# A change to a kernel

A Trainium2 kernel in raw Bass. Each change is traced through the code before it is run; then its result is given, and at the end why.

## The inputs

From the reference program:

~~~python
D_MODEL = 1024
BATCH = 1
SEQ = 512
DEPTH = 1
EPS = 1e-6
NEG_INF = -1e30
FORCE_SCORE = 1e4
N_BRANCH = 3
GMLP_WIDTH = 1024
GMLP_GROUPS = 4
GMLP_GROUP_DIM = GMLP_WIDTH // GMLP_GROUPS
GMLP_CHUNK = 128
NSA_HEADS = 16
NSA_KV_GROUPS = 4
NSA_HEAD_DIM = 64
NSA_HPG = NSA_HEADS // NSA_KV_GROUPS
NSA_Q_WIDTH = NSA_HEADS * NSA_HEAD_DIM
NSA_KV_WIDTH = NSA_KV_GROUPS * NSA_HEAD_DIM
CMP_BLOCK = 32
CMP_STRIDE = 16
CMP_HIDDEN = 256
SEL_BLOCK = 64
SEL_TOP_N = 16
WINDOW = 512
NSA_Q_CHUNK = 64
RNN_WIDTH = 1024
RNN_HEADS = 16
RNN_HEAD_DIM = RNN_WIDTH // RNN_HEADS
CONV_WIDTH = 4
LRU_C = 8.0
D_FF = -(-8 * D_MODEL // (3 * 256)) * 256
IN_SPLITS = (GMLP_WIDTH, GMLP_WIDTH, NSA_Q_WIDTH, 6 * NSA_KV_WIDTH, N_BRANCH * NSA_HEADS, RNN_WIDTH, RNN_WIDTH, N_BRANCH * D_MODEL)
D_IN = sum(IN_SPLITS)
DEPTH_2 = 2
ATT_PATTERNS = ((128, 1), (512, 4), (2048, 16))
N_ATT_GROUPS = 3
ATT_HEADS_PER_GROUP = 4
ATT_HEAD_DIM = 128
ATT_OUT = ATT_HEADS_PER_GROUP * ATT_HEAD_DIM
def setup_inputs(seed=0):
    out = dict(first_inputs(seed))
    for name, value in second_inputs(seed + 1).items():
        if name != "x":
            out[name + "_2"] = value
    return out
def setup_inputs(seed=0):
    import zlib
    import numpy as np
    out = dict(_drawn_inputs(seed))
    spreads = {}
    factors = {'gmlp_ln_g': 2.895,
     'gmlp_ln_b': 3.111,
     'nsa_pe_k': 8.0,
     'rnn_ba': 6.623,
     'rnn_bx': 4.555,
     'norm_w_2': 8.0,
     'b_ada_2': 8.0,
     'ret_gn_w_2': 8.0,
     'final_norm_w_2': 5.71}
    for name, (base, spread) in spreads.items():
        noise = np.random.default_rng([zlib.crc32(name.encode()), seed]).standard_normal(out[name].shape)
        drawn = base * np.exp(spread * noise) if base else spread * noise
        out[name] = __import__('jax').numpy.asarray(drawn.astype(out[name].dtype))
    for name, factor in factors.items():
        out[name] = (out[name] * factor).astype(out[name].dtype)
    return out
~~~

## The kernel

This version passes the check below. Parts that the changes do not touch are left out, as marked.

~~~python
import numpy as np
import concourse.bass as bass
from concourse import mybir
from contextlib import ExitStack
S = 512
D = 1024
KT = D // 128
TT = S // 128
D_FF = 2816
FT = D_FF // 128
EPS = 1e-6
NEG = -1e30
# ... lines 13 to 28 left out
ALL = slice(0, 512)
HALF = (slice(0, 256), slice(256, 512))
SC = 128 ** -0.5
class Signal:
    counting = True
    def __init__(self, sem, step=1):
        self.sem, self.step, self.n, self.at = sem, step, 0, {}
    def __call__(self, *key):
        return self.named(key)
    def named(self, *keys):
        self.n += self.step
        for key in keys:
            assert self.at.setdefault(key, self.n) == self.n, key
        return self.sem, self.step
    def by(self, *key):
        return self, self.at.get(key, 0) if Signal.counting else self.at[key]
    def now(self):
        return self, self.n
class Counted:
    def then_inc(self, sem, step):
        return self
    def wait_ge(self, sem, value):
        pass
# ... lines 52 to 56 left out
def flat(points):
    for p in points:
# ... lines 59 to 62 left out
        elif p is not None:
            yield p
def f(ap):
    return ap.bitcast(F32)
def each(t):
    return [t[:, k, :] for k in range(t.shape[1])]
def by_half(*tiles):
    return [[t[:, c] for t in tiles] for c in HALF]
# ... lines 71 to 89 left out
class Banks:
    def __init__(self, which, held):
        self.which, self.held, self.turn = which, held, 0
    def take(self):
        while True:
# ... lines 95 to 98 left out
    def past(self, others):
        while self.which[self.turn % len(self.which)] in others:
            self.turn += 1
class Norm:
    def __init__(self, name, sqs, acc, before=None, by="dve"):
        self.name, self.sqs, self.acc, self.before, self.by = name, sqs, acc, before, by
        self.summed, self.freed, self.tail = {0: None, 1: None}, {}, {0: [], 1: []}
        self.direct = [KT - 1, KT - 1]
class Split:
    def __init__(self, hi, lo, kt):
        self.hi, self.lo, self.kt = hi, lo, kt
        self.h, self.l = [(None, None)] * kt, [(None, None)] * kt
        self.spent, self.spent_k = None, {}
    def spent_at(self, k):
        return self.spent_k.get(k, self.spent)
# ... lines 114 to 117 left out
def program(nc, A, out):
# ... lines 119 to 121 left out
    def signal(name, step=1):
        signals.append(Signal(ctx.enter_context(nc.semaphore(name)), step))
# ... lines 124 to 145 left out
    Hhi = at("Hhi", 40, [128, KT, 512], F32R)
    Hlo = at("Hlo", 56, [128, KT, 512], F32R)
# ... lines 148 to 202 left out
    FF = at("FF", R0, [128, FT, 512])
    Flo = at("Flo", R0, [128, FT, 512], F32R)
    Fhi = at("Fhi", R0 + 44, [128, FT, 512], F32R)
# ... lines 206 to 303 left out
    act_pair, dve_pair, pool_pair = signal("act_pair"), signal("dve_pair"), signal("pool_pair")
    block_done = signal("block_done")
    pool_norm, pool_nsa, pool_att, pool_ret = signal("pool_norm"), signal("pool_nsa"), signal("pool_att"), signal("pool_ret")
    class Order:
        def __init__(self, e):
            self.e, self.passed = e, {}
        def wait_ge(self, *points):
            for s, value in flat(points):
                if self.passed.get(s, 0) < value:
                    self.e.wait_ge(s.sem, value)
                    self.passed[s] = value
# ... lines 315 to 326 left out
        twice = cmp_qk = cmp_softmax = cmp_weights = cmp_turn = qk = least = exps = weights = turn = high_part = low_part = nothing
        times = cmp_times = out_high = out_add = out_split = merge_gate = merge_b = merge_y = merge_branch = merge_split = nothing
        ada_begin = ada_row = ada_end = o_evac = o_times = x_add = raw_evac = ffn_gate = ffn_up = first_gated = nothing
        angle_begin = angle_turns = angle_part = angle_end = nothing
        to_queries = to_keys = rows_split = near_split = v_copy = v_turn = silu2 = att_qk = att_qk_dilated = att_least = att_exps = nothing
        att_join = att_weights = att_turn = att_times_near = att_times_dilated = att_apart = att_add = att_out = nothing
        rotate_first = rotate_second = rotate_split = ret_qk = ret_decay = ret_av = ret_stats = ret_aggr = ret_turn = nothing
        pair_round = pair_sum = pair_rest = blocks_apart = blocks_round = blocks_rest = block_sums = nothing
        first_copy = second_copy = gate_first = between = up_second = gate_second = block_gate = f_high = f_low = nothing
        att_split = ret_split = proj_gate = proj_att = proj_ret = x_out = weighted = final = nothing
        def stream(self):
            self.src = [(A[x], i) for x in ("wa", "wb") for i in range(A[x].shape[0])]
# ... lines 339 to 345 stand in the diff
            for x in more[name]:
                self.slot_free[x], self.stays[x] = list(points), True
                self.free.append(x)
            return more[name]
        def retire(self, slots):
            for x in slots:
                self.stays[x] = False
            self.free = [x for x in self.free if self.stays[x]]
        def gone(self, slots):
            assert not any(self.slot[s] in slots for s in range(self.t // 8, self.sent))
            return [self.slot_free[x] for x in slots]
        def send(self, most=8):
            while self.sent < len(self.src) and self.free and most:
                most -= 1
# ... lines 360 to 366 stand in the diff
                    self.rest_weights(self.cut, self.slot[self.cut], k, n, by)
                self.parts[self.cut], self.rested[self.cut] = n, dve_rest if by == "dve" else w_rest
                self.cut += 1
        def pump(self):
            self.cut_to(min(self.old - 1, self.cut + 1))
            self.send()
            self.old = self.sent
        def tile(self, calm=False):
            s, k = divmod(self.t, 8)
            if k == 0 and calm:
                self.cut_to(s)
            elif k == 0:
                self.pump()
                self.cut_to(s)
                for gen in list(self.beside):
                    if next(gen, None) is None:
                        self.beside.remove(gen)
            self.t += 1
            first = k - k % self.parts[s]
            return Tile(s, k, self.slot[s], w_rounded.by(s, first), self.rested[s].by(s, first))
        def whole(self):
            tile = self.tile()
            self.t += 7
            n = self.parts[tile.s]
            return tile.s, tile.x, [[w_rounded.by(tile.s, k), self.rested[tile.s].by(tile.s, k)] for k in range(0, 8, n)]
# ... lines 392 to 396 left out
        def later(self, gen):
            self.back.append([gen, 0])
            return self.back[-1]
        def tick(self, n=1):
            for _ in range(n):
                for task in list(self.back):
                    task[1] -= 1
                    while task[1] <= 0:
                        try:
                            task[1] += next(task[0])
# ... lines 407 to 409 left out
        def finish(self, task):
            if task in self.back:
                for _ in task[0]:
# ... lines 413 to 417 left out
        def product(self, X, key, evac, kt=KT, singly=False):
            b = self.main.take()
            for k in range(kt):
# ... lines 421 to 427 left out
                if ends:
                    X.spent = sums.by(*key, 0)
                    self.freed[b] = evac(banks[b][:, :], sums.by(*key, 0), ALL)
                yield 1
        def product_t(self, X, key, width, spots, evac, tokens=lambda x, t: x[:, 128 * t:128 * t + 128]):
# ... lines 433 to 435 left out
            for k in range(KT):
                if k % per == 0:
                    s, slab, ready = self.whole()
                    hi, lo = (x[:, :, :].rearrange("p k n -> p (k n)") for x in (slab.hi, slab.lo))
                cols = slice(width * (k % per), width * (k % per) + width)
                for t, (b, c) in enumerate(spots):
# ... lines 442 to 450 left out
                    if t == most and k == KT - 1:
                        X.spent = sums.by(*key, t)
# ... lines 453 to 456 left out
        def halves(self, parts, before=None, after=None, deep=1, cuts={}, calm=False):
            kept, over = {}, 0
            for h, c in enumerate(HALF):
                for n0 in range(0, len(parts), deep):
                    group = range(n0, min(n0 + deep, len(parts)))
                    if h == 0 and deep > 1:
                        for n in group:
                            for k in parts[n][1]:
# ... lines 465 to 467 left out
                    if h and deep > 1 and n0 == 0:
                        self.cut_to(self.cut + 1)
                    bank = [open_[h] if open_ else self.wide.take() for _, _, _, _, open_ in parts[n0:n0 + deep]]
                    for x, k in enumerate(parts[n0][1]):
                        for n in group:
                            X, ks, key, evac, open_ = parts[n]
# ... lines 474 to 478 left out
                            if h and tile.ends:
# ... lines 480 to 483 left out
                                if over in cuts:
                                    self.cut_to(self.cut, 4, cuts[over])
                            if (x * len(group) + n) % 2:
                                yield 1
                            if ends:
                                X.spent = sums.by(*key, c.start)
# ... lines 490 to 492 left out
        def norm_add(self, N, k, x, x_ready, c, scale=1., by=None):
# ... lines 494 to 501 left out
            self.square(q, x, key, scale, by, [x_ready, [N.freed.get((i, h)) for h in hs], N.before])
# ... lines 503 to 516 left out
        def norm_end(self, N, c, gap=1):
            h = c.start // 256
            b = self.wide.take()
            parts = [(N.acc, N.summed[h])] + [(N.sqs[i], done) for i, done in N.tail[h]]
            self.row_sums(N, h, banks[b][:, 0:2], parts, self.freed[b])
# ... lines 522 to 535 left out
        def normed(self, c, N, x_ready, hs, scale, shift, H_free, *before, by=None, pauses={}, odds=(4, 6)):
            gone = [None] * len(hs)
            h = c.start // 256
            def rest(k, odd):
# ... lines 540 to 543 left out
                self.H.h[k] = tuple(act_norm.by("h", N.name, k, i) if i <= h else None for i in range(2))
                old = self.H.l[k]
                self.H.l[k] = (done, None) if h == 0 else (old[0], done)
# ... lines 547 to 561 left out
        def raw_input(self, h):
            if h == 0:
                self.cut_to(0, 4, "dve")
# ... lines 565 to 568 left out
            if h == 0:
                self.cut_to(1, 4, "dve")
        def squares(self, h):
            c = HALF[h]
# ... lines 573 to 575 left out
        def begin(self, h):
            c, N = HALF[h], self.first
            yield 17 if h else 9
            for n in self.norm_end(N, c, 4):
                if h == 0:
                    self.cut_to(2, 4, "dve")
                    self.squares(1)
                    self.cut_to(3)
# ... lines 584 to 590 left out
            else:
                self.cut_to(5)
# ... lines 593 to 608 left out
        def evac_cmp(self, x, i):
            def evac(o, done, c):
                h = 0 if c == HALF[0] else 1
# ... lines 612 to 660 left out
        def recurrence(self):
            self.rec_start(0)
            for n in range(KT + 1):
                if n + 1 < KT:
                    while not self.gated[n + 1]:
# ... lines 666 to 679 left out
        def evac_k(self, gp, br):
            def evac(o, done, c):
# ... lines 682 to 690 left out
                self.later(split())
                return [dve_kqv.by("k", gp, br, 1)]
            return evac
        def evac_q(self, j):
            def evac(o, done, c):
# ... lines 696 to 701 left out
                if 3 < j < KT - 1:
                    self.later(rest())
                else:
                    for _ in rest():
# ... lines 706 to 720 left out
        def groups(self, gp):
            for br in range(2):
                yield from self.product(self.H, ("k", gp, br), self.evac_k(gp, br))
                if gp == 0:
                    yield from self.rnn_gates(6 + br)
            b = [self.main.take(), self.spots.pop(0)] if gp else [self.spots.pop(0) for _ in range(TT)]
            yield from self.product_t(self.H, ("v", gp), 256 if gp else 304,
# ... lines 728 to 730 left out
            for j in range(4 * gp, 4 * gp + 4):
                yield from self.product(self.H, ("q", j), self.evac_q(j))
# ... lines 733 to 748 left out
        def gmlp(self):
# ... lines 750 to 763 left out
            for n in range(KT):
# ... lines 765 to 769 left out
                if n % 2:
                    while not self.u_there[n]:
# ... lines 772 to 814 left out
        def scores(self, u):
# ... lines 816 to 819 left out
            had, last = [], []
            def least():
# ... lines 822 to 825 left out
                last.append(n)
            for n in range(4):
# ... lines 828 to 830 left out
                if last:
                    self.exps(u, last.pop(0))
# ... lines 833 to 835 left out
            while had or last:
                if had:
                    least()
                self.exps(u, last.pop(0))
# ... lines 840 to 849 left out
        def valued_(self, u, s, k):
            gp, i, pp, odd = SUBS[u]
            while ("pt", u, s) not in self.split_there:
# ... lines 853 to 861 left out
            while ("ct", v) not in self.split_there:
# ... lines 863 to 879 left out
        def values(self):
            last = []
            for u, (gp, i, pp, odd) in enumerate(SUBS):
                if odd == 0:
                    self.cmp_turned(gp, i, pp)
                for s in range(i + 1):
                    last.append(self.turned(u, s))
                    if len(last) > 2:
                        self.valued_(*last.pop(0))
                    yield 1
            for x in last:
                self.valued_(*x)
            while self.soon:
# ... lines 893 to 898 left out
        def branch_gates(self):
            for n in range(KT):
                yield from self.product(self.H, ("gb", n), self.evac_gb(n))
        def weave(self, *parts):
            most = max(n for _, n in parts)
            for r in range(most):
                for g, n in parts:
                    for _ in range((r + 1) * n // most - r * n // most):
                        self.go_on()
                        if next(g, None) is not None and g is self.filler:
                            self.tick()
        def drain(self, g):
            for _ in g:
# ... lines 912 to 960 left out
        def two_norms(self, h, name, dst, o_ready, N1, N2, x_ready, hs, scale, shift, H_free, *before):
            c = HALF[h]
# ... lines 963 to 970 left out
        def both(self, first_parts, next_parts, chain, name, cuts, *slots_free):
# ... lines 972 to 978 left out
            H_free = self.H.spent
            def before(h):
# ... lines 981 to 983 left out
                while self.emitted < 4:
                    tasks[0][1] = next(tasks[0][0])
            self.emitted = 0
            self.run(self.halves(first_parts, after=lambda h: tasks.append(self.later(chain(h, H_free))), cuts=cuts))
# ... lines 988 to 1005 left out
        def turned_to(self, L, hh, g, *points):
            def evac(o, done, c):
# ... lines 1008 to 1019 left out
                if g == 2:
                    self.turns.append(self.later(turn(self.to_turn)))
# ... lines 1022 to 1030 left out
        def dilated_values(self, L, hh, H, free):
            for g in (1, 2):
                self.run(self.product(H, ("bv", L, hh, g), self.turned_to(L, hh, g, free)))
# ... lines 1034 to 1038 left out
        def attend(self, L, hh):
            i2 = hh % 2
            last = []
            for n, ns in enumerate(((0, 1), (2, 3), (4,), (5,), (6,), (7,))):
# ... lines 1043 to 1049 left out
                for m in last:
                    self.att_exps(L, hh, m)
                last = []
                for m in ns:
                    self.att_least(L, hh, m, b, m == ns[0], self.p_free[i2])
                    last.append(m)
# ... lines 1056 to 1058 left out
            for m in last:
# ... lines 1060 to 1072 left out
            for x in range(4):
# ... lines 1074 to 1076 left out
                if x == 1:
# ... lines 1078 to 1081 left out
                    self.freed[obs[0]] = [act_att.by("apart", L, hh)]
# ... lines 1083 to 1093 left out
        def evac_turn(self, L, r, what, t, places, *points):
            def evac(o, done, c):
# ... lines 1096 to 1102 left out
                def parts():
# ... lines 1104 to 1107 left out
                self.turns.append(self.later(parts()))
# ... lines 1109 to 1167 left out
        def last(self, h, N):
            c = HALF[h]
# ... lines 1170 to 1175 left out
        def walk(self):
# ... lines 1177 to 1190 left out
            H = self.H = Split(each(Hhi), each(Hlo), KT)
# ... lines 1192 to 1200 left out
            t_half = [self.later(self.begin(h)) for h in range(2)]
# ... lines 1202 to 1205 left out
            self.extend("fifth", G.spent)
# ... lines 1207 to 1209 left out
            t_cmp = self.later(self.compress())
            self.gated = [False] * KT
            for j in range(KT):
                if j == 2:
                    t_soft = self.later(self.softplus())
                self.run(self.product(H, ("conv", j), self.evac_conv(j)))
# ... lines 1216 to 1219 left out
            t_rnn = self.later(self.recurrence())
# ... lines 1221 to 1223 left out
            for j in range(KT):
                self.run(self.product(H, ("rg", j), self.evac_rg(j)))
            self.u_there = [False] * KT
            self.load_gmlp()
            for i in range(2):
                self.run(self.product_t(H, ("vt", i), 512, [(b, 0) for b in ((2, 3, 4, 5), self.main.which)[i]], self.evac_vt(i)))
            t_gmlp = self.later(self.gmlp())
# ... lines 1231 to 1233 left out
            for j in range(KT):
# ... lines 1235 to 1238 left out
                self.run(self.product(H, ("u", j), self.evac_u(j)))
# ... lines 1240 to 1242 left out
            self.Y_h, self.Y_l = [[] for _ in range(KT)], [[] for _ in range(KT)]
            self.filler = self.groups(1)
            worth = self.values()
            for u in range(len(SUBS) + 2):
# ... lines 1247 to 1250 left out
                parts = [(self.filler, 8 if 16 <= u < 18 else (4, 4, 3, 3)[u // 4] if u < 16 else 4)]
                if u < len(SUBS):
                    gp, i, pp, odd = SUBS[u]
                    parts.append((self.scores(u), 8))
                    if pp == 0 and odd == 0 and u != 16:
                        parts.append((self.cmp_scores(gp, i), 5))
                if u >= 2:
                    parts.append((worth, SUBS[u - 2][1] + 1))
                self.weave(*parts)
# ... lines 1260 to 1267 left out
            self.beside.append(t_mod)
# ... lines 1269 to 1271 left out
            for br in range(2):
# ... lines 1273 to 1277 left out
                for n in range(KT):
                    self.run(self.product(H, ("g", br, n), self.evac_g(br, n)))
# ... lines 1280 to 1282 left out
            for _ in t_mod:
                pass
            self.beside.clear()
# ... lines 1286 to 1290 left out
            evac = self.evac_o("O", O, n_post, 0, o_ready, y_split)
            for n in range(3):
                self.run(self.product(MS, ("o", n), evac(n)))
            norm_done = self.both(
                [(MS, range(KT), ("o", n), evac(n), None) for n in range(3, KT)],
                [(H, range(KT), ("raw", i, x), (lambda o, done, c, i=i, x=x: self.raw(i, x, o, done, c)), None) for i, x in ((0, 0), (0, 1), (1, 0), (1, 1), (2, 0))],
                lambda h, H_free: self.two_norms(h, "O", O, o_ready, n_post, n_pre, x_ready, hu[h], lambda k: P("g_pre_ffn", k), None, H_free, x_again),
                "f", {2: "dve", 3: "dve"}, Y.spent)
            norm_done += [H.h[KT - 1][1], H.l[KT - 1][1]]
            F = Split(each(Fhi), each(Flo), FT)
            for i in range(2):
                self.first_gated(i)
# ... lines 1303 to 1315 stand in the diff
                    self.run(self.product(H, ("fg", n), self.evac_gate(n, norm_done)))
                if n == BLOCKS[0] - 1:
                    t_first = self.later(self.prepare(BLOCKS[0]))
                self.run(self.product(H, ("fu", n), self.evac_up(n, norm_done)))
            F.h = [(act_ffn.by("f", n),) * 2 for n in range(FT)]
            F.l = [(dve_ffn.by("f", n),) * 2 for n in range(FT)]
            f_done = dve_ffn.by("f", FT - 1)
# ... lines 1323 to 1333 stand in the diff
                pass
            self.beside.clear()
            open_ = [self.wide.take(), self.wide.take()]
            def opened():
                for k in range(4):
                    tile = self.tile()
                    for h, c in enumerate(HALF):
                        names = [("slab", tile.s)] * (h and tile.ends)
                        self.tile_sums(banks[open_[h]][:, 0:256], tile, F, k, c, k == 0, False, self.freed[open_[h]], names)
                    if tile.ends:
                        self.slab_done(tile.s)
                    yield 1
            self.run(opened())
            x_parts = [(F, range(4, FT), ("o2", 6), evac(6), open_), (F, range(FT), ("o2", 7), evac(7), None)]
            x_free = [act_ffn.by("f", FT - 1), f_done, dve_mod.by("g4", 1)]
            def x_chain(h, H_free, o_ready=o_ready, x_ready=x_ready):
                return self.two_norms(h, "O2", O2, o_ready, n_ffn, n_b, x_ready, hb[h],
                                      lambda k: s1[:, 0, k:k + 1], lambda k: mod[:, 0, k:k + 1], H_free, dve_mod.by("g4", 0))
            layer_free = lambda: [F.spent]
            for L in range(2):
                x_ready, x_parts, x_chain, x_free, layer_free = self.layer(L, H, x_ready, x_parts, x_chain, x_free, layer_free)
            self.pump()
            self.ready_sqrt()
            self.wide.past(self.main.which)
            tasks = []
            self.run(self.halves(x_parts, after=lambda h: tasks.append(self.later(x_chain(h, None)))))
            for t in tasks:
                self.finish(t)
            self.wait_stores()
# ... lines 1363 to 1375 stand in the diff
            s = self.cut
            assert s in self.pairs and s + 1 < self.sent
            self.cut += 2
            G, U = self.slot[s], self.slot[s + 1]
            self.pair_round(n, "G", G.hi[:, :, :], G.raw[:, :, :], G.come.by(s))
            for x in range(3):
                self.pair_sum(n, x, G, U, [G.come.by(s), U.come.by(s + 1)])
            self.pair_rest(n, "G0", G.lo[:, 0:4, :], G.raw[:, 0:4, :], G.hi[:, 0:4, :], dve_pair.by("sum", n, 2))
            self.pair_round(n, "U", U.hi[:, :, :], U.raw[:, :, :], dve_pair.by("sum", n, 1))
            yield 4
            self.pair_sum(n, 3, G, U, None)
            self.pair_rest(n, "G1", G.lo[:, 4:8, :], G.raw[:, 4:8, :], G.hi[:, 4:8, :], dve_pair.by("sum", n, 3))
            yield 1
            self.pair_round(n, "X", WThi[n % 2][:, :, :, :], WTf[n % 2][:, :, :, :], dve_pair.by("sum", n, 3))
# ... lines 1390 to 1393 left out
        def block(self, n, p, *points):
            s = self.slabs_of[n]
            b = BLOCK_BANKS[n % 2][{1: 1, 2: 0, 6: 1, 5: 2, 7: 1, 4: 1, 3: 2}[p]]
            names = [(n, p)]
            w = {1: "G", 2: "G", 4: "U", 5: "U"}.get(p, "X")
            ready = [act_pair.by(n, w), points, act_pair.by("blocks", {5: 0, 6: 1, 7: 2, 4: 3}[p]) if p > 3 else None]
            ready_lo = [pool_pair.by(n, "G0" if p == 1 else "G1") if w == "G" else dve_pair.by(n, w)]
            ready_t = dve_pair.by("blocks", {5: 0, 6: 1, 7: 2, 4: 3}[p]) if p > 3 else None
# ... lines 1402 to 1411 left out
            else:
                k0, c = (0, 4, 4)[p - 1], HALF[p == 3]
                X = [(Hhi[:, k0 + k, c], Hlo[:, k0 + k, c]) for k in range(4)]
            self.block_sums(banks[b][:, 0:256], W, X, p in (1, 2, 5), [ready, self.freed[b] if p in (1, 2, 5) else None], ready_t, ready_lo, names)
            if p in (2, 4):
                x = self.slot[s + (p == 4)]
                self.slot_free[x] = [block_done.by(n, p)]
# ... lines 1419 to 1431 left out
        def in_blocks(self):
            last = None
            for n in BLOCKS:
                A_, B_, E_ = BLOCK_BANKS[n % 2]
                self.slabs_of[n] = self.t // 8
# ... lines 1437 to 1442 left out
                more_ = n + 1 in BLOCKS
                g = self.prepare(n + 1) if more_ else None
                if more_:
                    next(g)
                else:
                    self.cut_to(self.cut)
                if last is not None:
                    self.block_ends(last)
                if more_:
                    next(g)
                if last is not None:
                    self.block_gated(last)
                self.block(n, 6, act_ffn.by("c1", n))
                self.between(n, banks[B_][:, 0:256])
                if more_:
                    next(g)
                self.block(n, 5)
                self.second_copy(n, banks[E_][:, 0:256])
                if more_:
                    next(g)
                else:
                    self.cut_to(self.cut)
                self.block(n, 7, act_ffn.by("u2", n))
                self.up_second(n, banks[B_][:, 0:256])
# ... lines 1467 to 1478 stand in the diff
            for _ in gen:
                next(gen, None)
                yield 1
        def raw(self, i, x, o, done, c):
            self.raw_evac(i, x, o, done, c)
            return [act_ffn.by("raw", i, x, c.start)]
        def evac_gate(self, n, norm_done):
            def evac(o, done, c):
                self.ffn_gate(n, o, done, norm_done)
                return [dve_ffn.by("gate", n)]
            return evac
        def evac_up(self, n, norm_done):
# ... lines 1491 to 1494 left out
        def rotations(self, norm_done):
            self.load_angles(norm_done)
            self.angle_begin(norm_done)
            yield 5
            for i, (period, bits, count) in enumerate(((8192 * np.pi, 6, 9), (2 * np.pi, 10, 5), (2 * np.pi, 10, 5))):
                self.angle_turns(i, period)
                rest = period
                for _ in range(count):
                    if rest == 0:
                        break
                    unit = 2. ** (np.floor(np.log2(abs(rest))) + 1 - bits)
                    part = np.round(rest / unit) * unit
                    self.angle_part(float(part))
                    rest -= part
                    yield 5
            self.angle_end()
        def layer(self, L, H, x_ready, x_parts, x_chain, x_slots_free, layer_free):
# ... lines 1512 to 1514 left out
            begun = self.both(x_parts,
                              [(H, range(KT), (t, L, 0, g), (self.to_k if t == "bk" else self.to_q)(L, 0, g), None)
# ... lines 1517 to 1519 left out
            begun += [H.h[KT - 1][1], H.l[KT - 1][1]]
# ... lines 1521 to 1527 left out
            for hh in range(4):
                i2 = hh % 2
                v_free = self.v_free[i2]
                if hh:
                    self.dilated_values(L, hh, H, v_free)
                for g in range(3 if hh else 0):
                    self.run(self.product(H, ("bk", L, hh, g), self.to_k(L, hh, g)))
                for g in range(0 if hh else 2, 3):
                    self.run(self.product(H, ("bq", L, hh, g), self.to_q(L, hh, g)))
                if hh == 0:
                    self.dilated_values(L, hh, H, v_free)
                    self.run(self.product_t(H, ("vn", L), 512, [(b, 0) for b in (2, 3, 6, 7)], self.evac_near(L, begun)))
                near_done = att_valued.by(L, 0, 3) if hh > 1 else None
                self.run(self.product(H, ("za", L, hh), self.silu(("za", L, hh), YAT[:, hh, :], begun, near_done)))
                while self.turns:
# ... lines 1543 to 1545 left out
                task = self.later(self.attend(L, hh))
            self.rot_free, self.dec_free = {"q": begun, "k": begun}, [begun, begun]
            self.a_free, self.af_free, self.o_free = [begun] * 4, [begun] * 2, begun
            for r in range(4):
                i2 = r % 2
                for t in range(2):
                    self.run(self.product(H, ("rk", L, r, t), self.evac_turn(L, r, "k", t, rk[i2], self.k_free[i2])))
                for t in range(2):
                    self.run(self.product(H, ("rq", L, r, t), self.evac_turn(L, r, "q", t, rq[i2], self.q_free[i2])))
                for t in range(2):
                    self.run(self.product(H, ("zr", L, r, t), self.silu(("zr", L, r, t), ZR[2 * r + t][:, :],
                                                                       self.q_free[i2], self.k_free[i2], self.v_free[i2])))
                if r % 2 == 0:
                    self.finish(task)
                    b = [self.main.take(), 6, 7, self.main.take()]
                    self.run(self.product_t(H, ("rv", L, r // 2), 512, [(x, 0) for x in b], self.in_rows(L, r // 2, self.v_free)))
                while self.turns:
# ... lines 1563 to 1565 left out
                task = self.later(self.retain(L, r))
# ... lines 1567 to 1576 left out
            for n in range(KT):
                self.run(self.product(H, ("ga", L, n), self.evac_ga(L, "a", n)))
# ... lines 1579 to 1585 left out
            for n in range(KT):
                self.run(self.product(H, ("gr", L, n), self.evac_ga(L, "r", n)))
                self.run(self.product(RS, ("pr", L, n), self.evac_ret(L, n, [self.q_free[1], self.k_free[1], self.v_free[1], YS.spent])))
            WS.h = [(act_proj.by("w", L, k),) * 2 for k in range(KT)]
            WS.l = [(dve_proj.by("w", L, k),) * 2 for k in range(KT)]
            N = Norm(f"x{L}", nB[0:2], nB[2], RS.spent)
            if L:
                N.direct[0] = KT
            x_ready = {}
            for n in range(4 + L):
                self.run(self.product(WS, ("wo", L, n), self.evac_out(L, n, N, x_ready, x_free)))
            x_parts = [(WS, range(KT), ("wo", L, n), self.evac_out(L, n, N, x_ready, x_free), None) for n in range(4 + L, KT)]
            def x_chain(h, H_free):
                if L:
                    yield from self.last(h, N)
                    return
                c = HALF[h]
                yield 5 if h else 3
                yield from self.norm_end(N, c, 2)
                yield from self.normed(c, N, lambda k, c: x_ready[k, c.start // 256], hC[h], lambda k: s1[:, 1, k:k + 1],
# ... lines 1606 to 1612 stand in the diff
    WIDTH = (128, 256, 256, 256, 256, 256, 256, 256)
    START = [sum(WIDTH[:n]) for n in range(8)]
    NEAR = [(0, s, [(START[s] + WIDTH[s] - 128, s)] + ([(START[s + 1], s + 1)] if s < 3 else [])) for s in range(4)]
    PACKS = [[NEAR[0], NEAR[2]], [NEAR[1], NEAR[3]]]
    PACKS += [[(g, r, [(START[4 + r] + 128 * (g - 1), r)]) for r in (r0, r0 + 1) for g in (1, 2)] for r0 in (0, 2)]
    NEAR_AT = (7, 3)
    def sub(u):
        slot = u % 3
        return [small[:, 4 * (3 * a + slot):4 * (3 * a + slot) + 4] for a in range(3)]
    def stat_parts(i2):
        st = stat[i2]
        return st, st[:, 96:104], st[:, 104:112], st[:, 112:120]
# ... lines 1625 to 1633 left out
    class Sp(Order):
        def load_start(self):
            self.e.dma_start(par[:, :], A["par"]).then_inc(*par_in(0))
        def load_x(self, i):
            c, ks = HALF[i // 2], slice(4 * (i % 2), 4 * (i % 2) + 4)
# ... lines 1639 to 1683 left out
        def store(self, h, i, c):
            ks = slice(2 * i, 2 * i + 2)
# ... lines 1686 to 1691 left out
    class Pe(Order):
# ... lines 1693 to 1714 left out
        def block_sums(self, o, W, X, start, ready, ready_t, ready_lo, names):
# ... lines 1716 to 1722 left out
            ins.then_inc(*block_done.named(*names))
# ... lines 1724 to 1731 left out
        def row_sums(self, N, h, o, parts, bank_free):
            for n, (x, done) in enumerate(parts):
                for t in range(2):
                    self.wait_ge(done, ready0.by("ones"), bank_free)
                    ins = self.mm(o[:, t:t + 1], x[:, 256 * h + 128 * t:256 * h + 128 * t + 128], ones[:, 0:1],
                                  n + t == 0, n + 1 == len(parts) and t == 1)
# ... lines 1738 to 1742 left out
        def cmp_hidden(self, x, n, j, b, bank_free):
            self.wait_ge(act_cmp.by("block", x, 15), dve_cmp.by("last block", x), w1_in[x].by(0), bank_free)
# ... lines 1745 to 1771 left out
        def cmp_qk(self, gp, i, h, b, bank_free):
            q = (slice(0, 128), 4 * gp + h, slice(128 * i, 128 * i + 128))
# ... lines 1774 to 1815 left out
        def att_qk(self, L, hh, n, b, first, final, bank_free):
            q, k, x = qB[hh % 2][0], kB[hh % 2][0], slice(128 * n, 128 * n + 128)
# ... lines 1818 to 1823 left out
            else:
                keys, col = slice(128 * n - 128, 128 * n + 128), 0 if first else 256
# ... lines 1826 to 1828 left out
        def att_qk_dilated(self, L, hh, n, b, bank_free):
            x = slice(128 * (n - 4), 128 * (n - 4) + 128)
# ... lines 1831 to 1874 left out
        def ret_av(self, L, r, n, b, bank_free):
            i2, o = r % 2, banks[b][:, 256 * (n % 2):256 * (n % 2) + 256]
            for mb in range(n + 1):
                x = (slice(0, 128), slice(128 * (n - mb), 128 * (n - mb) + 128))
# ... lines 1879 to 1886 left out
    class Act(Order):
# ... lines 1888 to 1895 left out
        def gained(self, h, k):
            self.wait_ge(x_in[2 * h + k // 4].by(0), par_in.by(0))
            self.put(Ghi[k][:, HALF[h]], XR[:, k, HALF[h]], ACT.Copy, scale=P("g_pre_mix", k)).then_inc(*act_norm("raw", k, h))
        def roots_out(self, N, h):
            self.wait_ge(N.m)
            self.put(RT[:, HALF[h]], N.r).then_inc(*act_norm("roots", h))
        def square(self, q, x, key, scale, by, points):
            if by is None:
# ... lines 1904 to 1908 left out
        def h_rounded(self, N, k, c, t, shift, points):
            h = c.start // 256
            self.wait_ge(dve_norm.by("scaled", N.name, k, h), *points)
            if shift is None:
                self.put(Hhi[:, k, c], t).then_inc(*act_norm("h", N.name, k, h))
            else:
                self.put(Hhi[:, k, c], t, ACT.Identity, scale=1.0, bias=shift).then_inc(*act_norm("h", N.name, k, h))
        def h_rest(self, N, k, c, t, shift, odd, who):
            h = c.start // 256
            if odd and shift is not None:
# ... lines 1919 to 2020 left out
                self.wait_ge(dve_merge.by("m sum", br, n), dve_merge.by("b", KT - 1))
                self.put(MShi[:, n, :], M[:, n, :]).then_inc(*act_merge("m", n))
        def o_evac(self, name, dst, n, o, c, g, points):
            self.wait_ge(ready0.by("gh"), *points)
            self.put(dst[:, n, c], o, ACT.Copy, scale=gh[:, g + n:g + n + 1]).then_inc(*act_o(name, n, c.start))
        def raw_evac(self, i, x, o, done, c):
            self.wait_ge(done)
            self.put((raw_third if i == 2 else (f1, f2)[x][i])[:, c], o).then_inc(*act_ffn("raw", i, x, c.start))
        def first_gated(self, i):
            self.wait_ge(act_ffn.by("raw", i, 0, 256))
            self.put(th[i][:, :], f1[i][:, :], ACT.Tanh, scale=.5).then_inc(*act_ffn("tanh", i))
        def ffn_gate(self, n, o, done, norm_done):
# ... lines 2033 to 2039 stand in the diff
            self.put(hi, raw).then_inc(*act_pair(n, what))
        def first_copy(self, n, b):
            self.wait_ge(block_done.by(n, 1), dve_ffn.by("gate" if n - 2 in BLOCKS else "up", n - 2))
            self.put(cg[n % 2][:, 0:256], b).then_inc(*act_ffn("c1", n))
        def second_copy(self, n, e):
            self.wait_ge(block_done.by(n, 5), dve_ffn.by("up", n - 2))
            self.put(c2[n % 2][:, :], e).then_inc(*act_ffn("p5", n))
        def between(self, n, b):
            self.wait_ge(block_done.by(n, 6), dve_ffn.by("c12", n - 2) if n - 2 in BLOCKS else dve_ffn.by("up", n - 2))
            self.put(cu[n % 2][:, :], b).then_inc(*act_ffn("u2", n))
        def block_gate(self, n, b):
            self.wait_ge(dve_ffn.by("c12", n), dve_ffn.by("gate", n - 2))
            self.put(th[n % 2][:, :], cg[n % 2][:, :], ACT.Tanh, scale=.5).then_inc(*act_ffn("tanh", n))
        def f_high(self, k, free):
            self.wait_ge(dve_ffn.by("up", k), free)
            self.put(Fhi[:, k, :], FF[:, k, :]).then_inc(*act_ffn("f", k))
# ... lines 2056 to 2100 left out
        def att_turn(self, L, hh, x, k, b, bank_free, t_free):
            c = 128 * sum(len(have) for _, _, have in PACKS[x])
            self.wait_ge(att_turned.by("p", L, hh, x), t_free)
            self.put(tB[k][:, 0, 0:c], banks[b][:, 0:c]).then_inc(*act_att("t", L, hh, x))
        def att_apart(self, L, hh, ob):
# ... lines 2106 to 2109 left out
            ins.then_inc(*act_att("apart", L, hh))
# ... lines 2111 to 2137 left out
        def weighted(self, n, c):
            self.wait_ge(dve_proj.by("x", 1, n, c.start))
            self.put(fin_all[:, n, c], XR[:, n, c], ACT.Copy, scale=P("fin", n)).then_inc(
                *act_o.named(*(("weighted", n, h) for h in range(2) if c in (ALL, HALF[h]))))
    class Dve(Order):
        def tt(self, o, a, b, op):
            return self.e.tensor_tensor(o, a, b, op)
        def ts(self, o, a, s1_, s2_, op0, op1=None):
            if s2_ is None:
# ... lines 2147 to 2160 left out
        def gained(self, h, k):
            c = HALF[h]
# ... lines 2163 to 2181 left out
        def h_rest(self, N, k, c, t, shift, odd, who):
# ... lines 2183 to 2186 left out
            if shift is not None:
                self.stt(Hlo[:, k, c], t, shift, f(Hhi[:, k, c]), ALU.add, ALU.subtract).then_inc(*dve_norm("rest", N.name, k, h))
            else:
                self.tt(Hlo[:, k, c], t, f(Hhi[:, k, c]), ALU.subtract).then_inc(*dve_norm("rest", N.name, k, h))
# ... lines 2191 to 2227 left out
        def cmp_pairs(self, x, i, o, done, c):
            self.wait_ge(done, act_norm.by("roots", 0 if c == HALF[0] else 1))
# ... lines 2230 to 2237 left out
        def cmp_block(self, x, j):
            if j == 0:
                self.e.memset(blk[x][:, :, :, 31:32], 0.0).then_inc(*dve_cmp("last block", x))
# ... lines 2241 to 2422 left out
            self.tt(x, x, dst[:, k:k + 2, c], ALU.add).then_inc(*dve_o("x", name, k, h))
        def first_gated(self, i):
            self.wait_ge(act_ffn.by("tanh", i))
            self.stt(f1[i][:, :], th[i][:, :], 1., f1[i][:, :], ALU.add, ALU.mult).then_inc(*dve_ffn("gate", i))
            self.wait_ge(dve_ffn.now(), act_ffn.by("raw", i, 1, 256))
            self.tt(FF[:, i, :], f1[i][:, :], f2[i][:, :], ALU.mult).then_inc(*dve_ffn("up", i))
        def ffn_gate(self, n, o, done, norm_done):
            i = n % 2
            self.wait_ge(act_ffn.by("tanh", n), dve_ffn.by("up", n - 2))
            self.stt(f1[i][:, :], th[i][:, :], 1., o, ALU.add, ALU.mult).then_inc(*dve_ffn("gate", n))
        def ffn_up(self, n, o, done, norm_done):
            i = n % 2
# ... lines 2435 to 2453 stand in the diff
            self.wait_ge(act_pair.by("blocks", j))
            self.tt(HTlo[:, j, :, :], HTf[:, j, :, :], f(HThi[:, j, :, :]), ALU.subtract).then_inc(*dve_pair("blocks", j))
        def pair_sum(self, n, x, G, U, points):
            a11, a12, a21, a22 = G.raw[:, 0:4, :], G.raw[:, 4:8, :], U.raw[:, 0:4, :], U.raw[:, 4:8, :]
            X = WTf[n % 2]
            free = block_done.by(n - 2, {0: 7, 2: 6, 3: 3}[x]) if x != 1 and n - 2 in BLOCKS else None
            if x < 2:
                self.wait_ge(points, free, dve_ffn.by("gate", 2))
            else:
                self.wait_ge(dve_pair.by("sum", n, x - 1), free)
            o, a, b, op = ((X[:, 0, :, :], a11, a21, ALU.subtract), (a21, a21, a22, ALU.add),
                           (X[:, 1, :, :], a21, a11, ALU.subtract), (X[:, 2, :, :], a12, X[:, 1, :, :], ALU.subtract))[x]
            self.tt(o, a, b, op).then_inc(*dve_pair("sum", n, x))
        def pair_rest(self, n, what, lo, raw, hi, *points):
            if what in ("U", "X"):
                self.wait_ge(act_pair.by(n, what))
                self.tt(lo, raw, f(hi), ALU.subtract).then_inc(*dve_pair(n, what))
        def gate_first(self, n, a):
            self.wait_ge(block_done.by(n, 2), act_ffn.by("c1", n))
            x = cg[n % 2][:, 0:256]
            self.tt(x, x, a, ALU.add).then_inc(*dve_ffn("c11", n))
        def up_second(self, n, b):
            self.wait_ge(block_done.by(n, 7), act_ffn.by("p5", n))
            x = c2[n % 2][:, :]
            self.tt(x, x, b, ALU.add).then_inc(*dve_ffn("c22", n))
        def gate_second(self, n, e):
            self.wait_ge(block_done.by(n, 3), act_ffn.by("u2", n))
# ... lines 2481 to 2585 left out
        def att_turn(self, L, hh, x, k, b, bank_free, t_free):
            c = 128 * sum(len(have) for _, _, have in PACKS[x])
            self.wait_ge(act_att.by("t", L, hh, x))
            self.tt(tB[k][:, 1, 0:c], banks[b][:, 0:c], f(tB[k][:, 0, 0:c]), ALU.subtract).then_inc(*dve_att("t", L, hh, x))
        def att_add(self, L, hh, r, ob):
            self.wait_ge(att_valued.by(L, hh, 3), act_att.by("apart", L, hh))
# ... lines 2592 to 2665 left out
    class Pool(Order):
# ... lines 2667 to 2677 left out
                self.e.tensor_tensor(acc, acc, q, ALU.add).then_inc(*pool_norm("add", *key))
        def h_rest(self, N, k, c, t, shift, odd, who):
            h = c.start // 256
            if who == "pool":
                self.wait_ge(act_norm.by("shifted" if shift is not None else "h", N.name, k, h))
                self.e.tensor_tensor(Hlo[:, k, c], t, f(Hhi[:, k, c]), ALU.subtract).then_inc(*pool_norm("rest", N.name, k, h))
# ... lines 2684 to 2695 left out
        def out_split(self, u, v):
            gp, i, pp, odd = SUBS[u]
            j = 4 * gp + 2 * pp
            y = (slice(0, 128), slice(j, j + 2), slice(128 * i, 128 * i + 128))
# ... lines 2700 to 2723 left out
    with ctx:
        block = ctx.enter_context(nc.Block())
        @block.tensor
        def _(eng):
            through(Pe(eng))
        @block.scalar
        def _(eng):
            through(Act(eng))
        @block.vector
        def _(eng):
            through(Dve(eng))
        @block.gpsimd
        def _(eng):
            through(Pool(eng))
        @block.sync
        def _(eng):
# ... lines 2740 to 2864 left out
~~~

## The check

Each version is built for the chip and then run in the instruction-level simulator with its race detector on. The run must end, and the outputs must be finite and agree with the reference within bounds. A version can fail by a data race, a semaphore race, a deadlock, NaN or inf, wrong values, a read of memory that it has not written, or a refusal by the build. The simulator fills memory that was never written with NaN and refuses most reads of bytes that still belong to an earlier tile.

## Change 1, to the kernel above

~~~diff
--- before.py
+++ after.py
@@ -339,7 +339,7 @@
             self.t, self.sent, self.cut, self.old = 0, 0, 0, 0
             self.slot, self.free = {}, list(ring)
             self.slot_free, self.stays = {x: [] for x in ring}, {x: True for x in ring}
-            self.parts, self.rested, self.beside = {}, {}, []
+            self.parts, self.rested, self.beside, self.by = {}, {}, [], "pool"
             at_ = A["wa"].shape[0] - FT - 2 * FT
             self.pairs = {at_ + 2 * n for n in BLOCKS}
         def extend(self, name, *points):
@@ -360,7 +360,8 @@
                 x = self.slot[self.sent] = self.free.pop(0)
                 self.load_slab(self.sent, x, *self.src[self.sent], self.slot_free[x])
                 self.sent += 1
-        def cut_to(self, s, n=8, by="pool"):
+        def cut_to(self, s, n=8, by=None):
+            by = by or self.by
             while self.cut <= s and self.cut < self.sent and self.cut not in self.pairs:
                 for k in range(0, 8, n):
                     self.round_weights(self.cut, self.slot[self.cut], k, n)
@@ -1303,13 +1304,13 @@
             norm_done.append(MS.spent)
             t_apart = self.later(self.apart(norm_done))
             self.ffn_gate(2, raw_third[:, :], act_ffn.by("raw", 2, 0, 256), norm_done)
-            self.slabs_of = {}
+            self.slabs_of, self.by = {}, "dve"
             for n in range(2, FT):
                 if n == BLOCKS[0]:
                     self.finish(t_apart)
                     self.finish(t_first)
                     self.in_blocks()
-                    self.later(self.f_splits(block_done.by(BLOCKS[-1], 3)))
+                    self.later(self.splits)
                 if n in BLOCKS:
                     continue
                 if n > 2:
@@ -1323,11 +1324,12 @@
             o_ready, x_ready = {}, {}
             n_ffn, n_b = Norm("ffn", n2[0:2], n2[2], f_done), Norm("b", n3[0:2] + n2[0:1] + n2[3:], n3[2], f_done, by="pool")
             evac = self.evac_o("O2", O2, n_ffn, 16, o_ready, f_done, H.spent)
-            t_rot = self.later(self.rotations(H.spent))
             t_mod = self.modulation(1, dve_ffn.by("up", FT - 1))
             for n in range(6):
                 self.run(self.product(F, ("o2", n), evac(n), kt=FT))
                 if n == 0:
+                    self.by = "pool"
+                    t_rot = self.later(self.rotations(H.spent))
                     self.beside.append(self.by_two(t_mod))
             self.finish(t_rot)
             for _ in t_mod:
@@ -1363,13 +1365,13 @@
         def apart(self, free):
             H = self.H
             self.wait_blocks = [[H.h[k], H.l[k]] for k in range(KT)] + [free]
-            for step in range(10):
+            for step in range(8):
                 self.blocks_apart(step)
-                if step in (2, 5, 7, 9):
-                    j = {2: 0, 5: 2, 7: 1, 9: 3}[step]
+                yield 2
+                j = {2: 0, 5: 1, 6: 2, 7: 3}.get(step)
+                if j is not None:
                     self.blocks_round(j)
-                yield 2
-                for j in {6: (0, 2), 8: (1,), 9: (3,)}.get(step, ()):
+                for j in {6: (0, 2), 7: (1, 3)}.get(step, ()):
                     self.blocks_rest(j)
                     yield 2
         def prepare(self, n):
@@ -1467,12 +1469,17 @@
                 if more_:
                     next(g, None)
                 last = n
+            self.splits = self.f_splits([block_done.by(last, 7)] * 6 + [block_done.by(last, 3)] * (FT - 6))
+            for _ in range(3):
+                next(self.splits)
             self.block_ends(last)
+            for _ in range(3):
+                next(self.splits)
             self.block_gated(last)
             self.old = self.sent
         def f_splits(self, free):
             for k in range(FT):
-                self.f_high(k, free)
+                self.f_high(k, free[k])
                 self.f_low(k)
                 yield 1
         def by_two(self, gen):
@@ -1606,7 +1613,7 @@
                                        lambda k: mod[:, 1, k:k + 1], H_free, dve_mod.by("g4", 1), RS.spent,
                                        pauses={} if h else {4: 1})
             return x_ready, x_parts, x_chain, [RS.spent, dve_proj.by("w", L, KT - 1)], lambda: [WS.spent, RS.spent, YS.spent]
-    BLOCKS = range(5, FT - 1)
+    BLOCKS = range(6, FT - 1)
     BLOCK_BANKS = ((0, 1, 2), (3, 4, 5))
     SUBS = [(gp, i, pp, odd) for gp in range(2) for i in range(TT) for pp in range(2) for odd in range(2)]
     ROWS = slice(0, 64), slice(64, 128)
@@ -2033,7 +2040,7 @@
             self.wait_ge(done, dve_ffn.by("gate", n - 2), norm_done)
             self.put(th[n % 2][:, :], o, ACT.Tanh, scale=.5).then_inc(*act_ffn("tanh", n))
         def blocks_round(self, j):
-            self.wait_ge(dve_pair.by("apart", {0: 2, 2: 5, 1: 7, 3: 9}[j]))
+            self.wait_ge(dve_pair.by("apart", {0: 2, 1: 5, 2: 4, 3: 7}[j]))
             self.put(HThi[:, j, :, :], HTf[:, j, :, :]).then_inc(*act_pair("blocks", j))
         def pair_round(self, n, what, hi, raw, *points):
             self.wait_ge(*points)
@@ -2435,19 +2442,12 @@
             self.wait_ge(done, dve_ffn.by("gate", n), norm_done)
             self.tt(FF[:, n, :], f1[i][:, :], o, ALU.mult).then_inc(*dve_ffn("up", n))
         def blocks_apart(self, step):
-            h = {(i, j): (f(Hhi[:, 4 * i:4 * i + 4, HALF[j]]), f(Hlo[:, 4 * i:4 * i + 4, HALF[j]])) for i in range(2) for j in range(2)}
             t1, t2, t3, t4 = (HTf[:, j, :, :] for j in range(4))
-            o, a, b, op = (
-                (t1, h[0, 1][0], h[0, 0][0], ALU.subtract),
-                (t4, h[0, 1][1], h[0, 0][1], ALU.subtract),
-                (t1, t1, t4, ALU.add),
-                (t3, h[1, 1][0], h[0, 1][0], ALU.subtract),
-                (t4, h[1, 1][1], h[0, 1][1], ALU.subtract),
-                (t3, t3, t4, ALU.add),
-                (t2, h[1, 1][0], t1, ALU.subtract),
-                (t2, t2, h[1, 1][1], ALU.add),
-                (t4, h[1, 0][0], t2, ALU.subtract),
-                (t4, t4, h[1, 0][1], ALU.add))[step]
+            def whole(o, i, j):
+                x = (slice(0, 128), slice(4 * i, 4 * i + 4), HALF[j])
+                return o, f(Hhi[x]), f(Hlo[x]), ALU.add
+            o, a, b, op = (whole(t1, 0, 0), whole(t3, 0, 1), (t1, t3, t1, ALU.subtract), whole(t2, 1, 1),
+                           (t3, t2, t3, ALU.subtract), (t2, t2, t1, ALU.subtract), whole(t4, 1, 0), (t4, t4, t2, ALU.subtract))[step]
             self.wait_ge(self.wait_blocks, dve_pair.now() if step else None)
             self.tt(o, a, b, op).then_inc(*dve_pair("apart", step))
         def blocks_rest(self, j):
~~~

### Trace

1. The hunks in order:
   - `stream` gains `self.by = "pool"`.
   - `cut_to` takes its default splitting engine from `self.by`.
   - The FFN part sets `self.by = "dve"` and queues a ready-made `self.splits`.
   - The rotations start after product `("o2", 0)`, where `self.by` returns to "pool".
   - `apart` has 8 steps with new round and rest points.
   - `in_blocks` creates `f_splits` with per-k free points and advances it 3 + 3 times.
   - `f_splits` uses `free[k]`.
   - `BLOCKS` becomes 6..20.
   - `blocks_round` has a new map.
   - `blocks_apart` has new arithmetic on HTf[0..3].

2. Arithmetic of `blocks_apart`, with Hij meaning hi + lo.
   - Steps 0 to 2: t1 = H00, t3 = H01, t1 = t3 - t1 = H01 - H00.
   - Steps 3 to 5: t2 = H11, t3 = H11 - H01, t2 = H11 - t1.
   - Steps 6 and 7: t4 = H10, t4 = H10 - t2.
   - The old list gave the same four values. Every step waits on `dve_pair.now()`, so the same-engine read-after-write that the Trainium skill's VectorE page warns about is covered. Each operand is fp32 SBUF with 3-D slices, which is legal.

3. Could a rounding read HTf too early? Final writes are t1 at step 2, t2 at 5, t3 at 4 and t4 at 7. The map `{0: 2, 1: 5, 2: 4, 3: 7}` names exactly these. `if j is not None` keeps j = 0. The rests come after their rounds: at step 6 rounds 0, 1 and 2 are emitted before rests 0 and 2, and at step 7 round 3 comes before rests 1 and 3. No t is rewritten after its final step. This closes.

4. `BLOCKS` from 6. `self.pairs` starts at at_ + 12. Slabs at_ + 10 and at_ + 11 go through ordinary products `fg 5` and `fu 5`. `prepare(6)` is queued before `fu 5`; the first tile of that product cuts through at_ + 11, so `self.cut` stands on at_ + 12 and `assert s in self.pairs` holds. For n = 6 `first_copy` waits `up 4`, and for n = 7 `up 5`: in each case the previous user of that parity. Banks 0, 1, 2 for n = 6 are guarded by `self.freed[b]`.

5. Splitting on DVE. `self.rested[...] = dve_rest if by == "dve"` matches the key read in `tile()`, where `first = k - k % self.parts[s]` is 0 for n = 8. The body of `rest_weights` is left out. A slab cut in `pump` was sent earlier (`self.old - 1`), so its slot points come from PE work emitted earlier. This opens no cycle by itself.

6. Early splits and memory. Fhi starts at R0 + 44 with 2 KiB per k, so k = 0..5 is 12 KiB. That is the size of three 4 KiB entries of a HT tensor, j = 0..2, used by parts 5, 6 and 7. A wait on `block_done.by(last, 7)` would cover them. The addresses of HT, WT and the copies are left out, so the overlap cannot be checked. `up` 0..5 are already emitted.

7. Can the remaining splits overtake their input? Before the change, all 22 were queued after `in_blocks`. Now six are spent, and k = 6..21 remain: 16 items. They are queued at n = 6, n = 6..20 are skipped by `continue`, and n = 21 then runs `fg 21` and `fu 21`, with 8 yields each.

   How many items does a tick run? `later` stores `[gen, 0]`. The first tick does `task[1] -= 1`, giving -1. `while task[1] <= 0` adds 1, giving 0, and runs again, giving 1. So the first tick emits two items, k = 6 and 7. The second goes 1 to 0, emits k = 8 and returns to 1. Every later tick emits one. After N ticks, N + 1 items are out.

8. Positions. `product` calls `evac` at k = 7 before its last `yield 1`, so `ffn_up(21)` is emitted after 8 + 7 = 15 yields. `run` is left out; with one tick per yield, as `product` and the `yield 1` counts suggest, 15 ticks have happened by then. A middle point: after the eight yields of `fg 21`, nine items are out, k = 6..14. After 15 ticks, 16 items are out: k = 6 + 15 = 21.

   So `f_high(21)` and `f_low(21)` are emitted at the tick after tile k = 6 of `fu 21`, before `ffn_up(21)`.

9. Consequence. On Act, `f_high(21)` does `self.wait_ge(dve_ffn.by("up", k), free)`. On DVE, `f_low(21)` must subtract Fhi[:, 21, :], so it needs `act_ffn` "f", 21; its body is left out, but without that wait it would read unwritten Fhi. `ffn_up(21)`, the only increment named `("up", 21)`, stands behind it in the DVE's in-order stream. DVE waits for Act and Act waits for DVE, so neither moves. In the version before, 15 ticks reached only k = 15, which explains why it passed.

   Does an assertion intervene? `by` takes its value from the counting pass, where the key is recorded later, so the wait is built with the full value and the circle remains.

10. Rotations. `finish(t_rot)` still follows the loop, and `H.spent` is unchanged because the products in between use F. `self.by` is "pool" again before the layers. Nothing is found here.

11. Weighing. The arithmetic, the block shift and the DVE weight splits close. The one fault found is the order of split 21 and `up 21`: a one-item overrun, certain on every schedule if `run` ticks once per yield. The hidden body of `run` and the hidden addresses behind `block_done.by(last, 7)` leave doubt. The forecast is a deadlock between Act and DVE at the end of the FFN's up products.

Verdict before the run: it deadlocks (chance of passing: 36 in 100).

### Result

The version deadlocked.

~~~text
DeadlockException: Deadlock detected!
simulate(): machine quiescent with 65 timeline(s) still parked — deadlock:
  core 0 I-17633: parked on SemWait { wait: SyncWait { sync_type: semaphore, id: 188, ant_name: Some("dve_ffn"), wait_mode: sem_ge_imm, wait_value: Some(111), wait_reg: None }, receive_overhead_ns: 8 }
  core 0 I-21612: parked on SemWait { wait: SyncWait { sync_type: semaphore, id: 171, ant_name: Some("act_ffn"), wait_mode: sem_ge_imm, wait_value: Some(99), wait_reg: None }, receive_overhead_ns: 7 }
[cut]
~~~

## Trying a fix

Steps 7 to 9 found it. Counting one `c1`-style set of four per block, `act_ffn` 99 is "f", 21, awaited by `f_low(21)`; likewise `dve_ffn` 111 is "up", 21 placed after all 22 splits, awaited by `f_high(21)`. The repair must queue split 21 behind `ffn_up(21)`.

~~~diff
--- before.py
+++ after.py
@@ -1311,5 +1311,5 @@
                     self.finish(t_first)
                     self.in_blocks()
-                    self.later(self.splits)
+                    self.later(self.splits)[1] = 6
                 if n in BLOCKS:
                     continue
~~~

With a count of 6, the first five ticks emit nothing and tick N emits split N, from k = 6. Fifteen ticks reach k = 15, the position of the passing version, so `ffn_up(21)` precedes split 21. The six early splits stay. The open risk is an overlap behind `block_done.by(last, 7)` at left-out addresses, or an order among the weight splits on DVE, which the deadlock could have hidden. Chance of passing: 77 in 100.

The patched version passed the check.

The run confirms the circle at split 21 and its removal; it does not settle the left-out addresses beyond the simulator, as the patched version was not run on a chip. The patch cures the fault by count: the six early splits stay, while the other sixteen start later than the change had them, in the places they had before it. No guard ties split 21 to `ffn_up(21)`, so another yield count or `BLOCKS` range needs a recount.

## Why change 1 failed

The deciding rule comes from the code: on an in-order engine, no wait may need, directly or through another engine, an increment queued behind it. The Trainium skill's TensorE page calls ScalarE and VectorE queues strict FIFO, so a chip would hang too (not run). Before the change, the queued splits began at k = 0, and the same ticks left split 21 behind `ffn_up(21)`.

The trace in hindsight. The forecast was right, and by the real cause. Steps 7 to 9 decided it, and they hold. Step 2 has a slip without effect: it says that every step waits on `dve_pair.now()`, but the code passes `None` at step 0, which reads nothing that `blocks_apart` wrote. Its "same four values" are the same in exact arithmetic; the sums are taken in another order, so their fp32 rounding may differ. Step 8 rested on the unprinted `run` and step 9 on the unprinted `f_low`; the thresholds 111 and 99 fit both, and the patched version, which only delays the sixteen queued splits, bears them out. Step 6 left the Fhi and HT overlap open for lack of addresses; the patched version keeps those early splits and passed, which settles it for the simulator only. Step 5 likewise left the body of `rest_weights` unseen.

To carry over. When a background generator is started early or drawn some items ahead, recount its last item against the foreground instruction it depends on: a wait that needs, directly or through another engine, an increment behind it in the same in-order stream closes a cycle, even by one item.
